# A change to a kernel

A Trainium2 kernel in raw Bass. Each change is traced through the code before it is run; then its result is given, and at the end why.

## The inputs

From the reference program:

~~~python
D_MODEL = 2048
BATCH = 1
SEQ = 256
DEPTH = 1
MLA_HEADS = 8
MLA_Q_RANK = 512
MLA_KV_RANK = 256
MLA_NOPE_DIM = 128
MLA_ROPE_DIM = 64
MLA_V_DIM = 128
MLA_QK_DIM = MLA_NOPE_DIM + MLA_ROPE_DIM
MLA_Q_BLOCK = 128
MOBA_HEADS = 8
MOBA_HEAD_DIM = 128
MOBA_BLOCK = 256
MOBA_TOPK = 3
MOBA_Q_CHUNK = 32
MLA_WIDTH = MLA_HEADS * MLA_V_DIM
MOBA_WIDTH = MOBA_HEADS * MOBA_HEAD_DIM
MIX_WIDTH = MLA_WIDTH + MOBA_WIDTH
IN_SPLITS = (MLA_Q_RANK, MLA_KV_RANK, MLA_ROPE_DIM, MOBA_WIDTH, MOBA_WIDTH, MOBA_WIDTH)
IN_PROJ_DIM = sum(IN_SPLITS)
FFN_DIM = 5632
ROPE_THETA = 10000.0
NORM_EPS = 1e-6
NEG_INF = -1e30
kernel_name = "hymba_mla_moba_macaron_block"
_drawn_inputs = setup_inputs
def setup_inputs(seed: int = 0) -> dict:
    key = jax.random.key(seed)
    ks = jax.random.split(key, 24)
    def w(k, fan_in, fan_out):
        return jax.random.normal(k, (DEPTH, fan_in, fan_out), jnp.float32) * fan_in ** -0.5
    def g(k, n):
        return 1.0 + 0.02 * jax.random.normal(k, (DEPTH, n), jnp.float32)
    return {
        "x": jax.random.normal(ks[0], (BATCH, SEQ, D_MODEL), jnp.float32),
        "ffn1_pre_g": g(ks[1], D_MODEL),
        "ffn1_w_gate": w(ks[2], D_MODEL, FFN_DIM),
        "ffn1_w_up": w(ks[3], D_MODEL, FFN_DIM),
        "ffn1_w_down": w(ks[4], FFN_DIM, D_MODEL),
        "ffn1_post_g": g(ks[5], D_MODEL),
        "mix_pre_g": g(ks[6], D_MODEL),
        "w_in": w(ks[7], D_MODEL, IN_PROJ_DIM),
        "mla_q_norm_g": g(ks[8], MLA_Q_RANK),
        "mla_kv_norm_g": g(ks[9], MLA_KV_RANK),
        "mla_w_uq": w(ks[10], MLA_Q_RANK, MLA_HEADS * MLA_QK_DIM),
        "mla_w_ukv": w(ks[11], MLA_KV_RANK, MLA_HEADS * (MLA_NOPE_DIM + MLA_V_DIM)),
        "mla_out_g": g(ks[12], MLA_WIDTH),
        "moba_out_g": g(ks[13], MOBA_WIDTH),
        "w_out": w(ks[14], MIX_WIDTH, D_MODEL),
        "mix_post_g": g(ks[15], D_MODEL),
        "ffn2_pre_g": g(ks[16], D_MODEL),
        "ffn2_w_gate": w(ks[17], D_MODEL, FFN_DIM),
        "ffn2_w_up": w(ks[18], D_MODEL, FFN_DIM),
        "ffn2_w_down": w(ks[19], FFN_DIM, D_MODEL),
        "ffn2_post_g": g(ks[20], D_MODEL),
    }
def setup_inputs(seed=0):
    import zlib
    import numpy as np
    out = dict(_drawn_inputs(seed))
    spreads = {}
    factors = {'ffn1_pre_g': 3.056,
     'ffn1_post_g': 4.423,
     'mla_q_norm_g': 6.387,
     'mla_kv_norm_g': 4.056,
     'mla_out_g': 22.667,
     'moba_out_g': 21.73,
     'mix_post_g': 10.629,
     'ffn2_pre_g': 19.875,
     'ffn2_post_g': 35.069}
    for name, (base, spread) in spreads.items():
        noise = np.random.default_rng([zlib.crc32(name.encode()), seed]).standard_normal(out[name].shape)
        drawn = base * np.exp(spread * noise) if base else spread * noise
        out[name] = __import__('jax').numpy.asarray(drawn.astype(out[name].dtype))
    for name, factor in factors.items():
        out[name] = (out[name] * factor).astype(out[name].dtype)
    return out
~~~

## The kernel

This version passes the check below. Parts that the changes do not touch are left out, as marked.

~~~python
from collections import namedtuple
from contextlib import ExitStack
import numpy as np
import concourse.bass as bass
from concourse import mybir
P = 128
TILES = 2
TOKENS = P * TILES
D = 2048
DC = D // P
FFN = 5632
FB = 256
N_FB = FFN // FB
FC = FFN // P
HEADS = 8
HD = 128
ROPE = 64
Q_RANK, KV_RANK = 512, 256
QC, KVC = Q_RANK // P, KV_RANK // P
BANK = 512
RAW = 4
PIECE = 2048
EPS = 1e-6
MASKED = -1e30
MOBA_SCALE = float(HD) ** -0.5
MLA_SCALE = float(HD + ROPE) ** -0.5
IN_BLOCKS, UQ_BLOCKS, UKV_BLOCKS, OUT_BLOCKS = 8, 4, 4, 4
LAT = KV_RANK + ROPE
UQ_WIDTH = 2 * (HD + ROPE)
GU1 = 0
DOWN1 = GU1 + 4 * N_FB
# ... lines 32 to 38 stand in the diff
HALF = FC // 2
B_GU1 = 0
B_IN = B_GU1 + N_FB
B_UQ = B_IN + IN_BLOCKS
B_UKV = B_UQ + UQ_BLOCKS
B_OUT = B_UKV + UKV_BLOCKS
# ... lines 45 to 48 left out
T_QK = T_CQ + 1
T_UQ = T_QK + 4
T_UKV = T_UQ + UQ_BLOCKS
T_GU2 = T_UKV + UKV_BLOCKS
K_GU1 = T_GU1
K_QK, K_UQ, K_UKV, K_GU2 = T_QK - 1, T_UQ - 1, T_UKV - 1, T_GU2 - 1
G_Q, G_KV = 4 * DC, 4 * DC + QC
G_ROWS = 4 * DC + QC + KVC
MOBA_TAB, MLA_TAB = 3 * HD // 2, 3 * ROPE // 2
(R_PRE1, R_POST1, R_PRE_MIX, R_KV, R_Q, R_MOBA, R_MLA, R_POST_MIX, R_PRE2, R_POST2) = range(10)
# ... lines 59 to 64 left out
def piece(first, i=0, step=0):
    return Piece(first + step * i, first % RAW, first // RAW + (step // RAW) * i, first % 2)
def build_layer(nc, x, xT_in, stream, gains, post_gains, rope, out):
    ctx = ExitStack()
    with ctx:
        def sb(name, shape, dt=F32, stack=ctx):
            return stack.enter_context(nc.sbuf_tensor(name, shape, dt))
        def sem(name):
            return ctx.enter_context(nc.semaphore(name))
        rows = sb("rows", [P, TILES, D])
        raw = sb("raw", [P, RAW, PIECE])
        w_hi = sb("w_hi", [P, 2, PIECE], F32R)
        w_lo = sb("w_lo", [P, 2, PIECE], F32R)
        gain_row = sb("gain_row", [P, D])
        ident = sb("ident", [P, P])
        mask = sb("mask", [P, 2 * P])
        gain_in = sb("gain_in", [G_ROWS, P])
        gain = sb("gain", [P, G_ROWS])
        tab = sb("tab", [P, TILES, MOBA_TAB + MLA_TAB])
        probs = sb("probs", [P, 2, 3 * P])
        sumsq = sb("sumsq", [P, TILES, 4])
        var = sb("var", [P, 10, TILES])
        rs = sb("rs", [P, 10, TILES])
        minus_half = sb("minus_half", [P, TILES])
        peak = sb("peak", [P, 2, TILES])
        shift = sb("shift", [P, 2, TILES])
        total = sb("total", [P, 2, TILES])
        rtotal = sb("rtotal", [P, 2, TILES])
        with ExitStack() as s:
            act_hi = sb("act_hi", [P, DC, TOKENS], F32R, s)
            act_lo = sb("act_lo", [P, DC, TOKENS], F32R, s)
        q2T = sb("q2T", [P, HEADS, TOKENS])
        k2T = sb("k2T", [P, HEADS, TOKENS])
        q2pT = sb("q2pT", [ROPE, HEADS, TOKENS])
# ... lines 99 to 104 stand in the diff
        k2pT = sb("k2pT", [ROPE, TOKENS])
        tab_r = sb("tab_r", [P, TILES, MOBA_TAB])
# ... lines 107 to 118 left out
            xT = sb("xT", [P, DC, TOKENS], F32, s)
# ... lines 120 to 123 left out
        masked = sb("masked", [P, 2, 3 * P])
        probsT = sb("probsT", [P, 2, 3 * P])
        sb("lat_pad", [P, 128])
        turn_in = sb("turn_in", [P, TILES, BANK])
        rot_a = sb("rot_a", [P, BANK])
# ... lines 129 to 131 left out
        banks = ctx.enter_context(nc.psum_tensor("banks", [P, 8, BANK], F32))
# ... lines 133 to 137 left out
        raw_landed = [sem(f"raw_landed{s}") for s in range(RAW)]
# ... lines 139 to 143 left out
        hi_ready = sem("hi_ready")
        lo_ready = sem("lo_ready")
        hid_hi_ready = sem("hid_hi_ready")
        piece_used = sem("piece_used")
        tile0_done = sem("tile0_done")
        rows_ready = sem("rows_ready")
        quad_turned = sem("quad_turned")
        act_hi_ready = sem("act_hi_ready")
        act_ready = sem("act_ready")
        squared = sem("squared")
        var_ready = sem("var_ready")
        rs_ready = sem("rs_ready")
        silu_ready = sem("silu_ready")
        taken = sem("taken")
        turned = sem("turned")
        kept = sem("kept")
        tab_scaled = sem("tab_scaled")
        rot_step = sem("rot_step")
# ... lines 162 to 168 stand in the diff
        shifted = sem("shifted")
        probs_ready = sem("probs_ready")
        probs_turned = sem("probs_turned")
        probs_kept = sem("probs_kept")
        head_ready = sem("head_ready")
        totalled = sem("totalled")
        head_out = sem("head_out")
        x_dram = x.rearrange("b (t p) d -> p (b t) d", p=P)
        out_dram = out.rearrange("b (t p) d -> p (b t) d", p=P)
        def cut(t, slot, chunks, width):
            return t[:, slot, 0:chunks * width].rearrange("p (c n) -> p c n", c=chunks)
        def result(block, t):
            return banks[:, 2 * (block % 2) + t, :]
        def tile_of(t):
            return slice(t * P, (t + 1) * P)
        def quarter(k):
# ... lines 185 to 196 stand in the diff
            def raw_free(pc):
                if not (isinstance(pc.index, int) and pc.index < RAW):
                    sp.wait_ge(lo_ready, pc.index - RAW + 1)
            def load(pc, width=PIECE):
                raw_free(pc)
                sp.dma_start(raw[:, pc.slot, 0:width], stream[:, bass.ds(pc.index, 1), 0:width]
                             .rearrange("p o n -> p (o n)")).then_inc(raw_landed[pc.slot], 16)
            def load_from(first, end):
                with sp.Fori(0, (end - first) // RAW) as i:
                    for n in range(RAW):
                        load(piece(first + n, i, RAW))
# ... lines 208 to 216 stand in the diff
                load(piece(IN + n), 4 * LAT)
            load_from(IN + 4, IN + 12)
            load_gain_row(1, 4)
# ... lines 220 to 227 stand in the diff
            for k in range(4):
                for t in range(TILES):
                    sp.wait_ge(rows_ready, 24 + 2 * k + t + 1)
                    sp.dma_start(out_dram[:, t, quarter(k)], rows[:, t, quarter(k)]).then_inc(stored, 16)
            sp.wait_ge(stored, 16 * 4 * TILES)
# ... lines 233 to 269 left out
        def _(act):
            def take_high(pc, width=PIECE):
                act.wait_ge(raw_landed[pc.slot], 16 * (pc.fills + 1))
                if not (isinstance(pc.index, int) and pc.index < 2):
                    act.wait_ge(piece_used, pc.index - 1)
                nc.scalar.activation(w_hi[:, pc.split, 0:width], raw[:, pc.slot, 0:width], ACT.Copy)\
                  .then_inc(hi_ready, 1)
            def turn_high(turn, k):
                if turn == 0:
                    act.wait_ge(xT_landed[k], 16)
                else:
# ... lines 281 to 287 stand in the diff
                if squares[0]:
                    act.wait_ge(squared, squares[0])
                nc.scalar.activation(scratch, of, ACT.Square, accum_out=sumsq[:, tile, col:col + 1])\
                  .then_inc(squared, 1)
                squares[0] += 1
# ... lines 293 to 295 left out
            def silu_block(stage, b):
                first = B_GU1 if stage == GU1 else B_GU2
                if not (isinstance(b, int) and b == 0):
                    act.wait_ge(taken, 2 * first + 2 * b)
                job = R_PRE1 if stage == GU1 else R_PRE2
                return first, job
            def gate(stage, b, parity):
                first, job = silu_block(stage, b)
                for t in range(TILES):
                    nc.scalar.activation(silu[:, t, :], result(parity, t)[:, 0:FB], ACT.Silu,
                                         scale=rs[:, job, t:t + 1]).then_inc(silu_ready, 1)
            def keep_hidden(stage, b):
                first = T_GU1 if stage == GU1 else T_GU2
                act.wait_ge(turned, first + b + 1)
# ... lines 310 to 323 stand in the diff
                take_high(piece(stage + 3))
                act.wait_ge(rs_ready, (R_PRE1 if stage == GU1 else R_PRE2) + 1)
# ... lines 326 to 394 left out
            def mix_in():
# ... lines 396 to 409 left out
                nc.scalar.copy(k2pT[:, :], banks[0:ROPE, 7, 0:TOKENS]).then_inc(kept, 1)
# ... lines 411 to 417 left out
                with act.Fori(0, 2) as n:
                    for e in range(2):
                        for i in range(4):
                            take_high(piece(IN + 12 + 4 * e + i, n, 8))
# ... lines 422 to 471 stand in the diff
                        act.wait_ge(tile0_done, FC + n + 1)
                    else:
# ... lines 474 to 485 stand in the diff
                    square_out(n - 1)
                    take_high(piece(OUT + 4 * n + 2))
                    take_high(piece(OUT + 4 * n + 3))
                take_high(piece(GU2))
                square_out(OUT_BLOCKS - 1)
                take_high(piece(GU2 + 1))
# ... lines 492 to 497 stand in the diff
            gate_up(GU1, 0)
            down(GU1, DOWN1)
# ... lines 500 to 510 left out
        def _(dve):
            def take_low(pc, width=PIECE):
                dve.wait_ge(hi_ready, pc.index + 1)
                nc.vector.tensor_tensor(w_lo[:, pc.split, 0:width], raw[:, pc.slot, 0:width],
                                        w_hi[:, pc.split, 0:width], ALU.subtract).then_inc(lo_ready, 1)
            def turn_low(turn, k):
                for j in range(4):
                    c = 4 * k + j
# ... lines 519 to 526 stand in the diff
                    dve.wait_ge(turned, turns + b)
                for t in range(TILES):
                    dve.wait_ge(silu_ready, b * 2 + (2 * turns_before(stage) + t + 1))
                    nc.vector.scalar_tensor_tensor(
                        out=hid[:, t, :], in0=result(parity, t)[:, FB:], scalar=rs[:, job, t:t + 1],
                        in1=silu[:, t, :], op0=ALU.mult, op1=ALU.mult).then_inc(taken, 1)
            def turns_before(stage):
                return 0 if stage == GU1 else N_FB
            def add_residual(job, turn, second_piece=None):
                for k in range(4):
                    for t in range(TILES):
                        if k == 0 and t == 0:
                            dve.wait_ge(rs_ready, job + 1)
                            dve.wait_ge(y_scaled, scaled_parts[job])
                        nc.vector.scalar_tensor_tensor(
                            out=rows[:, t, quarter(k)], in0=scaled[:, t, quarter(k)], scalar=rs[:, job, t:t + 1],
                            in1=rows[:, t, quarter(k)], op0=ALU.mult, op1=ALU.add).then_inc(rows_ready, 1)
                    if turn is not None and k >= 1:
                        turn_low(turn, k - 1)
                    if turn is not None and k == 1:
                        take_low(*second_piece)
                if turn is not None:
# ... lines 549 to 556 stand in the diff
                multiply_hidden(stage, 0, 0)
                take_low(piece(stage + 6))
# ... lines 559 to 565 left out
            def take_low_down(pc, n, hid_base):
                dve.wait_ge(hi_ready, pc.index + 1)
# ... lines 568 to 685 left out
            def split_q2(j):
                dve.wait_ge(piece_used, UQ + j + 1)
                dve.wait_ge(turned, T_UQ + j)
                for t in range(TILES):
                    if t == 1:
                        dve.wait_ge(taken, 2 * (B_UQ + j) + 1)
# ... lines 692 to 695 left out
                    a, b, to = rotate(to, of[:, :, HD:].rearrange("p h (a d) -> p h a d", a=2),
                                      tab_q[:, t, :], 2, ROPE // 2)
# ... lines 698 to 707 stand in the diff
                                            of[:, :, 0:HD], rs[:, R_KV, t:t + 1], None, ALU.mult)
                    nc.vector.tensor_scalar(v2[:, t, 2 * j * HD:(2 * j + 2) * HD].rearrange("p (h n) -> p h n", h=2),
                                            of[:, :, HD:], rs[:, R_KV, t:t + 1], None, ALU.mult).then_inc(taken, 1)
            def latent_up():
                uq_width = QC * 2 * (HD + ROPE)
                dve.wait_ge(rs_ready, R_Q + 1)
                for t in range(TILES):
                    nc.vector.tensor_scalar(tab_q[:, t, :], tab[:, t, MOBA_TAB:], rs[:, R_Q, t:t + 1],
                                            None, ALU.mult).then_inc(tab_scaled, 1)
# ... lines 717 to 720 left out
                split_q2(0)
                take_low(piece(UQ + 2), uq_width)
# ... lines 723 to 780 stand in the diff
                    take_low(piece(OUT + 4 * n + 1))
                    scale_out(n - 1)
# ... lines 783 to 786 left out
            def scale_out(n):
                for t in range(TILES):
# ... lines 789 to 801 stand in the diff
            scale_down(1, 4)
            add_residual(R_POST1, 1, (piece(IN + 1), 4 * LAT))
            mix_in()
            latent_up()
# ... lines 806 to 811 stand in the diff
            add_residual(R_POST2, None)
        @block.tensor
        def _(pe):
            def three_passes(out_ap, hi, lo, rhs_hi, rhs_lo, start, stop, chain=False):
                nc.tensor.matmul(out_ap, hi, rhs_hi, start=start, stop=False, skip_group_check=chain)
                nc.tensor.matmul(out_ap, hi, rhs_lo, start=False, stop=False, skip_group_check=chain)
# ... lines 818 to 839 stand in the diff
                        mm = three_passes(result(parity, t)[:, 0:width], act_hi[:, c, tile_of(t)],
                                          act_lo[:, c, tile_of(t)], rhs_hi[:, j, :], rhs_lo[:, j, :],
                                          start=(c == 0), stop=(c == DC - 1))
                mm.then_inc(piece_used, 1)
# ... lines 844 to 951 left out
            def latent_block(pc, blk, first, chunks, rhs, width):
                pe.wait_ge(lo_ready, pc.index + 1)
                pe.wait_ge(taken, 2 * blk - 2)
                rhs_hi, rhs_lo = rhs
                for c in range(chunks):
                    for t in range(TILES):
                        mm = three_passes(result(blk, t)[:, 0:width], lat_hi[:, first + c, tile_of(t)],
                                          lat_lo[:, first + c, tile_of(t)], rhs_hi[:, c, :], rhs_lo[:, c, :],
                                          start=(c == 0), stop=(c == chunks - 1))
                return mm
# ... lines 962 to 971 left out
            def turn_k2(j):
                pe.wait_ge(taken, 2 * (B_UKV + j) + 2)
                pe.wait_ge(kept, K_UKV + j)
                for t in range(TILES):
                    for h in range(2):
                        mm = nc.tensor.transpose(banks[:, 4 + t, tile_of(h)], turn_in[:, t, tile_of(h)], ident[:, :])
                mm.then_inc(turned, 1)
            def latent_up():
                width = 2 * (HD + ROPE)
                for j in range(UQ_BLOCKS):
                    pc = piece(UQ + j)
                    rhs = [cut(w, pc.split, QC, width) for w in (w_hi, w_lo)]
                    latent_block(pc, B_UQ + j, 0, QC, rhs, width).then_inc(piece_used, 1)
# ... lines 985 to 1001 stand in the diff
                for t, at in ((0, slice(0, P)), (1, slice(P, 3 * P))):
                    keys = slice(0, (t + 1) * P)
                    if u < HEADS:
                        mm = nc.tensor.matmul(s[:, at], qkT[:, h, tile_of(t)], qkT[:, HEADS + h, keys],
                                              start=True, stop=True)
                    else:
                        nc.tensor.matmul(s[:, at], q2T[:, h, tile_of(t)], k2T[:, h, keys], start=True, stop=False)
                        mm = nc.tensor.matmul(s[:, at], q2pT[:, h, tile_of(t)], k2pT[:, keys], start=False, stop=True)
                mm.then_inc(scores_ready, 1)
            def turn_probs(u):
                a = u % 2
                pe.wait_ge(probs_ready, u + 1)
                if u >= 2:
                    pe.wait_ge(probs_kept, u - 1)
                for n in range(3):
                    mm = nc.tensor.transpose(banks[:, 2 + a, tile_of(n)], probs[:, a, tile_of(n)], ident[:, :])
                mm.then_inc(probs_turned, 1)
            def weigh_values(u):
                a, h = u % 2, u % HEADS
                values = v1 if u < HEADS else v2
                cols = slice(h * HD, (h + 1) * HD)
                pe.wait_ge(probs_kept, u + 1)
                if u >= 2:
                    pe.wait_ge(head_out, u - 1)
                nc.tensor.matmul(banks[:, 4 + a, 0:P], probsT[:, a, 0:P], values[:, 0, cols], start=True, stop=True)
                nc.tensor.matmul(banks[:, 4 + a, P:2 * P], probsT[:, a, P:2 * P], values[:, 0, cols],
                                 start=True, stop=False)
# ... lines 1029 to 1049 stand in the diff
                        if n_turn is not None:
                            pe.wait_ge(act_ready, DC * n_turn + 4 * i + j + 1)
                        for t in range(TILES):
                            mm = chunk(j, t)
                    mm.then_inc(piece_used, 1)
                else:
                    if n_turn is not None:
                        pe.wait_ge(act_ready, DC * (n_turn + 1))
                    for t in range(TILES):
                        for j in range(4):
# ... lines 1060 to 1071 stand in the diff
                        if i == 0 and n >= 2:
                            pe.wait_ge(squared, 16 + 2 * (n - 1))
# ... lines 1074 to 1094 left out
    return np.concatenate(parts, axis=1).astype(np.float32)
def lay_out_weights(w):
    stream = np.zeros((P, PIECES, PIECE), np.float32)
    def put(first, a):
        groups, cols, chunks, _, width = a.shape
        a = a.transpose(3, 1, 0, 2, 4).reshape(P, cols * groups, chunks * width)
        stream[:, first:first + cols * groups, 0:chunks * width] = a
    def cut_up(m, chunks, width):
        rows, cols = m.shape
        return m.reshape(rows // (chunks * P), chunks, P, cols // width, width).transpose(0, 3, 1, 2, 4)
    for n, gu, dn in ((1, GU1, DOWN1), (2, GU2, DOWN2)):
        gate, up = (cut_up(w[f"ffn{n}_w_{k}"][0], 4, FB) for k in ("gate", "up"))
        put(gu, np.concatenate([gate, up], axis=4))
        put(dn, cut_up(w[f"ffn{n}_w_down"][0], 2, D // 2))
    w_in = w["w_in"][0]
    rest = Q_RANK + LAT
    put(IN, cut_up(w_in[:, Q_RANK:rest], 4, LAT))
# ... lines 1112 to 1126 stand in the diff
        "x_turned": np.ascontiguousarray(x[0].reshape(TOKENS, DC, P).transpose(2, 1, 0)),
        "weights": lay_out_weights(w),
# ... lines 1129 to 1136 left out
    ins = {f"in_{n}": a for n, a in arrays.items()}
    return run_bass_kernel_spmd(nc, [ins], core_ids=[0]).results[0]["out_rows"]
~~~

## The check

Each version is built for the chip and then run in the instruction-level simulator with its race detector on. The run must end, and the outputs must be finite and agree with the reference within bounds. A version can fail by a data race, a semaphore race, a deadlock, NaN or inf, wrong values, a read of memory that it has not written, or a refusal by the build. The simulator fills memory that was never written with NaN and refuses most reads of bytes that still belong to an earlier tile.

## Change 1, to the kernel above

~~~diff
--- before.py
+++ after.py
@@ -32,7 +32,7 @@
 IN = DOWN1 + FC
 UQ = IN + 4 * IN_BLOCKS
 UKV = UQ + UQ_BLOCKS
-OUT = UKV + UKV_BLOCKS // 2
+OUT = UKV + UKV_BLOCKS
 GU2 = OUT + 4 * OUT_BLOCKS
 DOWN2 = GU2 + 4 * N_FB
 PIECES = DOWN2 + FC
@@ -99,6 +99,9 @@
         v2 = sb("v2", [P, TILES, HEADS * HD])
         with ExitStack() as s:
             hidT = sb("hidT", [P, FC, TOKENS], F32, s)
+        with ExitStack() as s:
+            mix_hi = sb("mix_hi", [P, DC // 2, TOKENS], F32R, s)
+            mix_lo = sb("mix_lo", [P, DC // 2, TOKENS], F32R, s)
         qkT = sb("qkT", [P, 2 * HEADS, TOKENS])
         v1 = sb("v1", [P, TILES, HEADS * HD])
         heads = sb("heads", [P, TILES, D])
@@ -162,7 +165,9 @@
         pe_rows = sem("pe_rows")
         lat_hi_ready = sem("lat_hi_ready")
         lat_ready = sem("lat_ready")
-        kv_half = sem("kv_half")
+        first_landed = sem("first_landed")
+        first_hi_ready = sem("first_hi_ready")
+        first_lo_ready = sem("first_lo_ready")
         y_scaled = sem("y_scaled")
         scores_ready = sem("scores_ready")
         peaked = sem("peaked")
@@ -185,12 +190,15 @@
             return slice(k * BANK, (k + 1) * BANK)
         def down_banks(half, t):
             return ((6, 0), (2, 4))[half][t]
-        def turn_bank(k, j):
-            return (6, 4)[k % 2] + j // 2
-        def turn_at(k, j):
-            return banks[:, turn_bank(k, j), (j % 2) * TOKENS:(j % 2 + 1) * TOKENS]
+        def turn_at(turn, k, j):
+            bank = ((0, 0, 4, 6) if turn == 2 else (6, 4, 6, 4))[k] + j // 2
+            return banks[:, bank, (j % 2) * TOKENS:(j % 2 + 1) * TOKENS]
+        def act_split(turn, c):
+            if turn == 2 and c < DC // 2:
+                return mix_hi[:, c, :], mix_lo[:, c, :]
+            return act_hi[:, c, :], act_lo[:, c, :]
         def turned_chunk(turn, c):
-            return xT[:, c, :] if turn == 0 else turn_at(c // 4, c % 4)
+            return xT[:, c, :] if turn == 0 else turn_at(turn, c // 4, c % 4)
         block = ctx.enter_context(nc.Block())
         @block.sync
         def _(sp):
@@ -208,9 +216,13 @@
             def load_gain_row(n, uses):
                 sp.wait_ge(y_scaled, uses)
                 sp.dma_start(gain_row[:, :], post_gains[n, :].partition_broadcast(P)).then_inc(gain_row_landed, 16)
+            sp.dma_start(raw[:, 0, 0:PIECE // 2], stream[:, 0, 0:PIECE // 2]).then_inc(first_landed, 16)
             for n in range(RAW):
-                load(piece(n))
+                if n:
+                    load(piece(n))
                 sp.dma_start(xT[:, 4 * n:4 * n + 4, :], xT_in[:, 4 * n:4 * n + 4, :]).then_inc(xT_landed[n], 16)
+                if n == 0:
+                    sp.dma_start(raw[:, 0, PIECE // 2:], stream[:, 0, PIECE // 2:]).then_inc(raw_landed[0], 16)
             sp.dma_start(rows[:, :, :], x_dram).then_inc(rows_landed, 16)
             load_from(RAW, IN)
             for n in range(4):
@@ -220,8 +232,8 @@
             load_from(IN + 12, UQ)
             for n in range(UQ_BLOCKS):
                 load(piece(UQ + n), QC * UQ_WIDTH)
-            load(piece(UKV))
-            load(piece(UKV + 1))
+            for n in range(UKV_BLOCKS):
+                load(piece(UKV + n), KVC * BANK)
             load_from(OUT, GU2 + 4)
             load_gain_row(2, 4 + 2 * OUT_BLOCKS)
             load_from(GU2 + 4, PIECES)
@@ -281,7 +293,7 @@
                     act.wait_ge(quad_turned, 4 * (turn - 1) + k + 1)
                 for j in range(4):
                     c = 4 * k + j
-                    nc.scalar.activation(act_hi[:, c, :], turned_chunk(turn, c), ACT.Copy,
+                    nc.scalar.activation(act_split(turn, c)[0], turned_chunk(turn, c), ACT.Copy,
                                          scale=gain[:, DC * turn + c:DC * turn + c + 1]).then_inc(act_hi_ready, 1)
             squares = [0]
             def square(of, scratch, tile, col):
@@ -310,14 +322,19 @@
                 nc.scalar.copy(hidT[:, bass.ds(2 * b, 2), :],
                                banks[:, 4, :].rearrange("p (c n) -> p c n", c=2)).then_inc(kept, 1)
             def gate_up(stage, turn):
-                if turn == 0:
-                    take_high(piece(stage))
                 turn_high(turn, 0)
                 if turn == 0:
+                    act.wait_ge(raw_landed[0], 16)
+                    nc.scalar.activation(w_hi[:, 0, PIECE // 2:], raw[:, 0, PIECE // 2:], ACT.Copy)\
+                      .then_inc(hi_ready, 1)
                     take_high(piece(stage + 1))
                 turn_high(turn, 1)
-                take_high(piece(stage + 2))
-                turn_high(turn, 2)
+                if turn == 0:
+                    turn_high(turn, 2)
+                    take_high(piece(stage + 2))
+                else:
+                    take_high(piece(stage + 2))
+                    turn_high(turn, 2)
                 turn_high(turn, 3)
                 act.wait_ge(rows_landed, 16)
                 square_rows()
@@ -422,50 +439,69 @@
                         keep_qk(2 * n + e)
                 for i in range(4):
                     take_high(piece(IN + 28 + i))
+            def take_high_half(pc, half):
+                cols = slice(half * PIECE // 2, (half + 1) * PIECE // 2)
+                if half == 0:
+                    act.wait_ge(raw_landed[pc.slot], 16 * (pc.fills + 1))
+                    act.wait_ge(piece_used, pc.index - 1)
+                ins = nc.scalar.activation(w_hi[:, pc.split, cols], raw[:, pc.slot, cols], ACT.Copy)
+                if half == 1:
+                    ins.then_inc(hi_ready, 1)
             def latent_up():
                 uq_width = QC * 2 * (HD + ROPE)
-                take_high(piece(UQ), uq_width)
-                take_high(piece(UQ + 1), uq_width)
-                take_high(piece(UQ + 2), uq_width)
+                for j in range(UQ_BLOCKS):
+                    take_high(piece(UQ + j), uq_width)
                 keep_q2(0)
-                take_high(piece(UQ + 3), uq_width)
+                take_high(piece(UKV), KVC * BANK)
                 keep_q2(1)
-                take_high(piece(UKV))
+                take_high(piece(UKV + 1), KVC * BANK)
                 keep_q2(2)
-                take_high(piece(UKV + 1))
+                take_high(piece(UKV + 2), KVC * BANK)
                 keep_q2(3)
+                take_high(piece(UKV + 3), KVC * BANK)
                 keep_k2(0)
                 take_high(piece(OUT))
                 keep_k2(1)
+                exponentials(0)
                 keep_k2(2)
-                take_high(piece(OUT + 1))
+                exponentials(1)
+                keep_probs(0)
                 keep_k2(3)
+            def exponentials(u):
+                a = u % 2
+                scale = MOBA_SCALE if u < HEADS else MLA_SCALE
+                act.wait_ge(shifted, u + 1)
+                if u >= 2:
+                    act.wait_ge(probs_turned, u - 1)
+                    act.wait_ge(totalled, u - 1)
+                nc.scalar.activation(probs[:, a, 0:P], masked[:, a, 0:P], ACT.Exp, bias=shift[:, a, 0:1],
+                                     scale=scale, accum_out=total[:, a, 0:1])
+                nc.scalar.activation(probs[:, a, P:], masked[:, a, P:], ACT.Exp, bias=shift[:, a, 1:2],
+                                     scale=scale, accum_out=total[:, a, 1:2]).then_inc(probs_ready, 1)
+            def keep_probs(u):
+                a = u % 2
+                act.wait_ge(probs_turned, u + 1)
+                if u >= 2:
+                    act.wait_ge(head_ready, u - 1)
+                nc.scalar.copy(probsT[:, a, :], banks[:, 2 + a, 0:3 * P]).then_inc(probs_kept, 1)
+            def square_heads(half, t):
+                act.wait_ge(head_out, (half + 1) * HEADS)
+                square(heads[:, t, half * D // 2:(half + 1) * D // 2], rot_a[:, :].bitcast(BF16), t, half)
             def attention():
-                for u in range(2 * HEADS + 1):
+                for u in range(2, 2 * HEADS + 1):
                     if u < 2 * HEADS:
-                        a = u % 2
-                        scale = MOBA_SCALE if u < HEADS else MLA_SCALE
-                        act.wait_ge(shifted, u + 1)
-                        if u >= 2:
-                            act.wait_ge(probs_turned, u - 1)
-                            act.wait_ge(totalled, u - 1)
-                        nc.scalar.activation(probs[:, a, 0:P], masked[:, a, 0:P], ACT.Exp, bias=shift[:, a, 0:1],
-                                             scale=scale, accum_out=total[:, a, 0:1])
-                        nc.scalar.activation(probs[:, a, P:], masked[:, a, P:], ACT.Exp, bias=shift[:, a, 1:2],
-                                             scale=scale, accum_out=total[:, a, 1:2]).then_inc(probs_ready, 1)
-                    if u >= 1:
-                        a = (u - 1) % 2
-                        act.wait_ge(probs_turned, u)
-                        if u >= 3:
-                            act.wait_ge(head_ready, u - 2)
-                        nc.scalar.copy(probsT[:, a, :], banks[:, 2 + a, 0:3 * P]).then_inc(probs_kept, 1)
-                    if u == HEADS + 3:
-                        square_heads(1, HEADS)
-                square_heads(0, 2 * HEADS)
-            def square_heads(half, done):
-                act.wait_ge(head_out, done)
-                for t in range(TILES):
-                    square(heads[:, t, half * D // 2:(half + 1) * D // 2], rot_a[:, :].bitcast(BF16), t, 1 - half)
+                        exponentials(u)
+                    keep_probs(u - 1)
+                    if u in (3, 4):
+                        take_high_half(piece(OUT + 1), u - 3)
+                    if u in (HEADS + 1, HEADS + 2):
+                        square_heads(0, u - HEADS - 1)
+                    if u == HEADS + 5:
+                        turn_high(2, 0)
+                    if u == HEADS + 7:
+                        turn_high(2, 1)
+                for t in range(TILES):
+                    square_heads(1, t)
             def square_out(n):
                 for t in range(TILES):
                     if t == 0:
@@ -474,12 +510,10 @@
                         act.wait_ge(piece_used, OUT + 4 * n + 4)
                     square(result(n, t), junk[:, 0:BANK], t, n)
             def mix_out():
-                turn_high(2, 0)
-                turn_high(2, 1)
                 take_high(piece(OUT + 2))
                 turn_high(2, 2)
+                take_high(piece(OUT + 3))
                 turn_high(2, 3)
-                take_high(piece(OUT + 3))
                 for n in range(1, OUT_BLOCKS):
                     take_high(piece(OUT + 4 * n))
                     take_high(piece(OUT + 4 * n + 1))
@@ -492,6 +526,9 @@
             act.dma_start(gain_in[:, :], gains).then_inc(gains_landed, 16)
             act.dma_start(tab[:, :, :], rope.rearrange("(t p) n -> p t n", p=P)).then_inc(tab_landed, 16)
             act.dma_start(gain_row[:, :], post_gains[0, :].partition_broadcast(P)).then_inc(gain_row_landed, 16)
+            act.wait_ge(first_landed, 16)
+            nc.scalar.activation(w_hi[:, 0, 0:PIECE // 2], raw[:, 0, 0:PIECE // 2], ACT.Copy)\
+              .then_inc(first_hi_ready, 1)
             act.wait_ge(gains_turned, 1)
             nc.scalar.copy(gain[:, :], banks[:, 7, 256:256 + G_ROWS]).then_inc(gains_kept, 1)
             act.wait_ge(gains_kept, 1)
@@ -519,8 +556,8 @@
                     if j % 2 == 0:
                         dve.wait_ge(act_hi_ready, DC * turn + c + 2)
                     nc.vector.scalar_tensor_tensor(
-                        out=act_lo[:, c, :], in0=turned_chunk(turn, c), scalar=gain[:, DC * turn + c:DC * turn + c + 1],
-                        in1=act_hi[:, c, :], op0=ALU.mult, op1=ALU.subtract).then_inc(act_ready, 1)
+                        out=act_split(turn, c)[1], in0=turned_chunk(turn, c),
+                        scalar=gain[:, DC * turn + c:DC * turn + c + 1], in1=act_split(turn, c)[0], op0=ALU.mult, op1=ALU.subtract).then_inc(act_ready, 1)
             def multiply_hidden(stage, b, parity):
                 blocks, turns, job = ((B_GU1, T_GU1, R_PRE1) if stage == GU1 else (B_GU2, T_GU2, R_PRE2))
                 if not (isinstance(b, int) and b == 0):
@@ -549,8 +586,6 @@
                     turn_low(turn, 3)
             scaled_parts = {R_POST1: 4, R_POST_MIX: 4 + 2 * OUT_BLOCKS, R_POST2: 8 + 2 * OUT_BLOCKS}
             def gate_up(stage):
-                for i in range(2, 4):
-                    take_low(piece(stage + i))
                 dve.wait_ge(rs_ready, (R_PRE1 if stage == GU1 else R_PRE2) + 1)
                 take_low(piece(stage + 4))
                 take_low(piece(stage + 5))
@@ -698,10 +733,7 @@
                     rotate_done(a, b, to, 10 + 2 * j + t + 1).then_inc(taken, 1)
             def split_kv2(j):
                 dve.wait_ge(turned, T_UKV + j)
-                if j % 2 == 0:
-                    dve.wait_ge(kv_half, j // 2 + 1)
-                else:
-                    dve.wait_ge(piece_used, UKV + j // 2 + 1)
+                dve.wait_ge(piece_used, UKV + j + 1)
                 for t in range(TILES):
                     of = result(j, t).rearrange("p (h n) -> p h n", h=2)
                     nc.vector.tensor_scalar(turn_in[:, t, 0:2 * HD].rearrange("p (h n) -> p h n", h=2),
@@ -723,58 +755,83 @@
                 split_q2(1)
                 take_low(piece(UQ + 3), uq_width)
                 split_q2(2)
-                take_low(piece(UKV))
+                take_low(piece(UKV), KVC * BANK)
                 split_q2(3)
-                take_low(piece(UKV + 1))
+                take_low(piece(UKV + 1), KVC * BANK)
                 split_kv2(0)
+                take_low(piece(UKV + 2), KVC * BANK)
                 split_kv2(1)
+                take_low(piece(UKV + 3), KVC * BANK)
+                mask_scores(0)
+                split_kv2(2)
                 take_low(piece(OUT))
-                split_kv2(2)
+                mask_scores(1)
                 split_kv2(3)
-                take_low(piece(OUT + 1))
+            def mask_scores(u):
+                a = u % 2
+                scale = MOBA_SCALE if u < HEADS else MLA_SCALE
+                s = banks[:, 6 + a, :]
+                dve.wait_ge(scores_ready, u + 1)
+                if u >= 2:
+                    dve.wait_ge(probs_ready, u - 1)
+                nc.vector.tensor_tensor_reduce(
+                    out=masked[:, a, 0:P], in0=s[:, 0:P], in1=mask[:, P:], scale=1.0, scalar=3 * MASKED,
+                    op0=ALU.add, op1=ALU.max, accum_out=peak[:, a, 0:1])
+                nc.vector.tensor_tensor_reduce(
+                    out=masked[:, a, P:], in0=s[:, P:3 * P], in1=mask[:, :], scale=1.0, scalar=3 * MASKED,
+                    op0=ALU.add, op1=ALU.max, accum_out=peak[:, a, 1:2]).then_inc(peaked, 1)
+                dve.wait_ge(peaked, u + 1)
+                nc.vector.tensor_scalar(shift[:, a, :], peak[:, a, :], -scale, None, ALU.mult)\
+                  .then_inc(shifted, 1)
+            def divide_head(u):
+                a = u % 2
+                at = u * HD
+                dve.wait_ge(probs_ready, u + 1)
+                nc.vector.reciprocal(rtotal[:, a, :], total[:, a, :]).then_inc(totalled, 1)
+                dve.wait_ge(totalled, u + 1)
+                dve.wait_ge(head_ready, u + 1)
+                for t in range(TILES):
+                    ins = nc.vector.tensor_scalar(heads[:, t, at:at + HD], banks[:, 4 + a, tile_of(t)],
+                                                  rtotal[:, a, t:t + 1], None, ALU.mult)
+                ins.then_inc(head_out, 1)
+            def take_low_half(pc, half):
+                cols = slice(half * PIECE // 2, (half + 1) * PIECE // 2)
+                dve.wait_ge(hi_ready, pc.index + 1)
+                ins = nc.vector.tensor_tensor(w_lo[:, pc.split, cols], raw[:, pc.slot, cols],
+                                              w_hi[:, pc.split, cols], ALU.subtract)
+                if half == 1:
+                    ins.then_inc(lo_ready, 1)
+            def scale_heads(k):
+                for t in range(TILES):
+                    nc.vector.tensor_scalar(heads[:, t, quarter(k)], heads[:, t, quarter(k)],
+                                            rs[:, R_MOBA if k < 2 else R_MLA, t:t + 1], None, ALU.mult)\
+                      .then_inc(rows_ready, 1)
             def attention():
-                for u in range(2 * HEADS + 2):
+                for u in range(2, 2 * HEADS + 2):
                     if u < 2 * HEADS:
-                        a = u % 2
-                        scale = MOBA_SCALE if u < HEADS else MLA_SCALE
-                        s = banks[:, a, :]
-                        dve.wait_ge(scores_ready, u + 1)
-                        if u >= 2:
-                            dve.wait_ge(probs_ready, u - 1)
-                        nc.vector.tensor_tensor_reduce(
-                            out=masked[:, a, 0:P], in0=s[:, 0:P], in1=mask[:, P:], scale=1.0, scalar=3 * MASKED,
-                            op0=ALU.add, op1=ALU.max, accum_out=peak[:, a, 0:1])
-                        nc.vector.tensor_tensor_reduce(
-                            out=masked[:, a, P:], in0=s[:, P:3 * P], in1=mask[:, :], scale=1.0, scalar=3 * MASKED,
-                            op0=ALU.add, op1=ALU.max, accum_out=peak[:, a, 1:2]).then_inc(peaked, 1)
-                        dve.wait_ge(peaked, u + 1)
-                        nc.vector.tensor_scalar(shift[:, a, :], peak[:, a, :], -scale, None, ALU.mult)\
-                          .then_inc(shifted, 1)
-                    if u >= 2:
-                        v = u - 2
-                        a = v % 2
-                        at = (D // 2 if v < HEADS else 0) + (v % HEADS) * HD
-                        dve.wait_ge(probs_ready, v + 1)
-                        nc.vector.reciprocal(rtotal[:, a, :], total[:, a, :]).then_inc(totalled, 1)
-                        dve.wait_ge(totalled, v + 1)
-                        dve.wait_ge(head_ready, v + 1)
-                        for t in range(TILES):
-                            ins = nc.vector.tensor_scalar(heads[:, t, at:at + HD], banks[:, 4 + a, tile_of(t)],
-                                                          rtotal[:, a, t:t + 1], None, ALU.mult)
-                        ins.then_inc(head_out, 1)
+                        mask_scores(u)
+                    if u == 2 * HEADS:
+                        turn_low(2, 1)
+                    divide_head(u - 2)
+                    if u in (5, 6):
+                        take_low_half(piece(OUT + 1), u - 5)
+                    if u == HEADS + 3:
+                        dve.wait_ge(rs_ready, R_MOBA + 1)
+                        dve.wait_ge(head_out, HEADS)
+                        scale_heads(0)
+                    if u == HEADS + 4:
+                        scale_heads(1)
+                    if u == HEADS + 6:
+                        turn_low(2, 0)
             def mix_out():
                 dve.wait_ge(rs_ready, R_MLA + 1)
                 dve.wait_ge(head_out, 2 * HEADS)
-                for k in range(4):
-                    for t in range(TILES):
-                        job = R_MLA if k < 2 else R_MOBA
-                        nc.vector.tensor_scalar(heads[:, t, quarter(k)], heads[:, t, quarter(k)],
-                                                rs[:, job, t:t + 1], None, ALU.mult).then_inc(rows_ready, 1)
-                    if k >= 1:
-                        turn_low(2, k - 1)
+                scale_heads(2)
+                scale_heads(3)
+                take_low(piece(OUT + 2))
+                turn_low(2, 2)
+                take_low(piece(OUT + 3))
                 turn_low(2, 3)
-                take_low(piece(OUT + 2))
-                take_low(piece(OUT + 3))
                 dve.wait_ge(gain_row_landed, 32)
                 for n in range(1, OUT_BLOCKS):
                     take_low(piece(OUT + 4 * n))
@@ -789,13 +846,20 @@
                     dve.wait_ge(squared, 16 + 2 * n + t + 1)
                     nc.vector.tensor_tensor(scaled[:, t, quarter(n)], result(n, t), gain_row[:, quarter(n)],
                                             ALU.mult).then_inc(y_scaled, 1)
+            dve.wait_ge(first_hi_ready, 1)
+            nc.vector.tensor_tensor(w_lo[:, 0, 0:PIECE // 2], raw[:, 0, 0:PIECE // 2], w_hi[:, 0, 0:PIECE // 2],
+                                    ALU.subtract).then_inc(first_lo_ready, 1)
             dve.wait_ge(gains_kept, 1)
-            take_low(piece(GU1))
             turn_low(0, 0)
+            dve.wait_ge(hi_ready, 1)
+            nc.vector.tensor_tensor(w_lo[:, 0, PIECE // 2:], raw[:, 0, PIECE // 2:], w_hi[:, 0, PIECE // 2:],
+                                    ALU.subtract).then_inc(lo_ready, 1)
             take_low(piece(GU1 + 1))
             turn_low(0, 1)
             turn_low(0, 2)
+            take_low(piece(GU1 + 2))
             turn_low(0, 3)
+            take_low(piece(GU1 + 3))
             gate_up(GU1)
             down(GU1, DOWN1, 2, 1)
             take_low(piece(IN), 4 * LAT)
@@ -806,6 +870,8 @@
             attention()
             mix_out()
             add_residual(R_POST_MIX, 3, (piece(GU2 + 1),))
+            take_low(piece(GU2 + 2))
+            take_low(piece(GU2 + 3))
             gate_up(GU2)
             down(GU2, DOWN2, 26, 3)
             scale_down(1, 28)
@@ -818,22 +884,30 @@
                 return nc.tensor.matmul(out_ap, lo, rhs_hi, start=False, stop=stop, skip_group_check=chain)
             def turn(n_turn, k):
                 source = heads if n_turn == 2 else rows
-                if k >= 2:
+                if n_turn != 2 and k >= 2:
                     pe.wait_ge(act_ready, DC * n_turn + 4 * (k - 1))
+                if n_turn == 2 and k == 1:
+                    pe.wait_ge(act_ready, DC * n_turn + 4)
                 for t in range(TILES):
                     pe.wait_ge(rows_ready, 8 * (n_turn - 1) + 2 * k + t + 1)
                     for j in range(4):
                         c = 4 * k + j
-                        mm = nc.tensor.transpose(turn_at(k, j)[:, tile_of(t)],
+                        mm = nc.tensor.transpose(turn_at(n_turn, k, j)[:, tile_of(t)],
                                                  source[:, t, c * P:(c + 1) * P], ident[:, :])
                 mm.then_inc(quad_turned, 1)
             def dense_piece(pc, i, blk, parity, width=BANK, n_turn=None):
-                pe.wait_ge(lo_ready, pc.index + 1)
+                halves = isinstance(pc.index, int) and pc.index == 0
+                if halves:
+                    pe.wait_ge(first_lo_ready, 1)
+                else:
+                    pe.wait_ge(lo_ready, pc.index + 1)
                 if i == 0 and not (isinstance(blk, int) and blk in (B_GU1, B_GU1 + 1)):
                     pe.wait_ge(taken, blk * 2 - 2)
                 rhs_hi, rhs_lo = cut(w_hi, pc.split, 4, width), cut(w_lo, pc.split, 4, width)
                 for j in range(4):
                     c = 4 * i + j
+                    if halves and j == 2:
+                        pe.wait_ge(lo_ready, 1)
                     if n_turn is not None:
                         pe.wait_ge(act_ready, DC * n_turn + c + 1)
                     for t in range(TILES):
@@ -985,17 +1059,20 @@
                     if j >= 1:
                         turn_q2(j - 1)
                 for j in range(UKV_BLOCKS):
-                    pc = piece(UKV + j // 2)
-                    rhs = [cut(w, pc.split, KVC, 2 * BANK)[:, :, quarter(j % 2)] for w in (w_hi, w_lo)]
-                    mm = latent_block(pc, B_UKV + j, QC, KVC, rhs, BANK)
-                    mm.then_inc(piece_used if j % 2 else kv_half, 1)
+                    pc = piece(UKV + j)
+                    rhs = [cut(w, pc.split, KVC, BANK) for w in (w_hi, w_lo)]
+                    latent_block(pc, B_UKV + j, QC, KVC, rhs, BANK).then_inc(piece_used, 1)
+                    if j >= 2:
+                        scores(j - 2)
                     if j == 0:
                         turn_q2(UQ_BLOCKS - 1)
                     else:
                         turn_k2(j - 1)
+                turn_probs(0)
+                scores(2)
                 turn_k2(UKV_BLOCKS - 1)
             def scores(u):
-                s = banks[:, u % 2, :]
+                s = banks[:, 6 + u % 2, :]
                 if u >= 2:
                     pe.wait_ge(peaked, u - 1)
                 h = u % HEADS
@@ -1029,21 +1106,25 @@
                 nc.tensor.matmul(banks[:, 4 + a, P:2 * P], probsT[:, a, 2 * P:], values[:, 1, cols],
                                  start=False, stop=True).then_inc(head_ready, 1)
             def attention():
-                pe.wait_ge(kept, K_GU2)
-                pe.wait_ge(taken, 2 * B_OUT)
-                for u in range(2 * HEADS + 2):
-                    if u < 2 * HEADS:
+                for u in range(2, 2 * HEADS + 2):
+                    if u == HEADS:
+                        pe.wait_ge(kept, K_GU2)
+                    if 2 < u < 2 * HEADS:
                         scores(u)
-                    if 1 <= u <= 2 * HEADS:
+                    if u <= 2 * HEADS:
                         turn_probs(u - 1)
-                    if u >= 2:
-                        weigh_values(u - 2)
+                    weigh_values(u - 2)
+                    if u == HEADS + 4:
+                        turn(2, 0)
+                    if u == HEADS + 7:
+                        turn(2, 1)
             def out_piece(pc, i, n, n_turn=None):
                 pe.wait_ge(lo_ready, pc.index + 1)
                 rhs_hi, rhs_lo = cut(w_hi, pc.split, 4, BANK), cut(w_lo, pc.split, 4, BANK)
                 def chunk(j, t):
                     c = 4 * i + j
-                    return three_passes(result(n, t), act_hi[:, c, tile_of(t)], act_lo[:, c, tile_of(t)],
+                    hi, lo = act_split(2, c)
+                    return three_passes(result(n, t), hi[:, tile_of(t)], lo[:, tile_of(t)],
                                         rhs_hi[:, j, :], rhs_lo[:, j, :], start=(c == 0), stop=(c == DC - 1))
                 if i < 3:
                     for j in range(4):
@@ -1060,12 +1141,12 @@
                             mm = chunk(j, t)
                         mm.then_inc(piece_used if t else tile0_done, 1)
             def mix_out():
-                turn(2, 0)
-                turn(2, 1)
-                out_piece(piece(OUT), 0, 0, 2)
+                pe.wait_ge(act_ready, 2 * DC + DC // 2)
+                out_piece(piece(OUT), 0, 0)
                 turn(2, 2)
+                out_piece(piece(OUT + 1), 1, 0)
                 turn(2, 3)
-                for i in range(1, 4):
+                for i in range(2, 4):
                     out_piece(piece(OUT + i), i, 0, 2)
                 for n in range(1, OUT_BLOCKS):
                     for i in range(4):
@@ -1112,15 +1193,16 @@
     put(IN + 4, cut_up(w_in[:, 0:Q_RANK], 4, BANK))
     put(IN + 8, cut_up(w_in[:, rest:], 4, BANK))
     put(UQ, cut_up(w["mla_w_uq"][0], QC, UQ_WIDTH))
-    put(UKV, cut_up(w["mla_w_ukv"][0], KVC, 2 * BANK))
-    put(OUT, cut_up(w["w_out"][0], 4, BANK))
+    put(UKV, cut_up(w["mla_w_ukv"][0], KVC, BANK))
+    w_out = w["w_out"][0]
+    put(OUT, cut_up(np.concatenate([w_out[D // 2:], w_out[:D // 2]]), 4, BANK))
     return stream
 def kernel(**inputs):
     import concourse.bacc as bacc
     from concourse.bass_utils import run_bass_kernel_spmd
     w = {name: np.asarray(a) for name, a in inputs.items()}
     x = np.ascontiguousarray(w["x"])
-    gains = [w[n][0] for n in ("ffn1_pre_g", "mix_pre_g", "mla_out_g", "moba_out_g", "ffn2_pre_g",
+    gains = [w[n][0] for n in ("ffn1_pre_g", "mix_pre_g", "moba_out_g", "mla_out_g", "ffn2_pre_g",
                                "mla_q_norm_g", "mla_kv_norm_g")]
     arrays = {
         "x": x,
~~~

### Trace

1. Hunks in order.
- Constants: `OUT = UKV + UKV_BLOCKS`, so IN=132, UQ=164, UKV=168, OUT=172, GU2=188, DOWN2=276, PIECES=320.
- SBUF: `mix_hi`, `mix_lo` sit in a stack that closes before `qkT`.
- Semaphores: `kv_half` goes; `first_landed`, `first_hi_ready`, `first_lo_ready` come.
- `turn_at` takes a turn; turn 2 uses banks 0, 0, 4, 6. `act_split` sends turn-2 chunks 0-7 to `mix_*`.
- Sync: piece 0 is loaded in halves; UKV is four pieces.
- ACT: `gate_up`, `latent_up` and `attention` are reordered; `exponentials(0/1)` and `keep_probs(0)` move among the `keep_k2` calls.
- DVE: the same kind of interleaving; `mask_scores(0/1)` move among the `split_kv2` calls, and scores are read from banks 6 and 7.
- PE: scores 0-2 and `turn_probs(0)` move into `latent_up`; the two waits that opened `attention` are replaced by `kept` at `u == HEADS`.
- Host: `w_out` halves and the two output gains are swapped.

2. Piece numbering. `load_from(OUT, GU2 + 4)` covers 172..192, five groups of four, and 172 % 4 = 0. UKV pieces 168..171 each raise `piece_used`, and `split_kv2` waits `UKV + j + 1`. `take_high(UKV+2)` waits `piece_used` 169, which is latent block 0. Width KVC*BANK = 1024 matches `cut_up(..., KVC, BANK)`. The numbering agrees.

3. Split piece 0. ACT converts columns 0:1024 after `first_landed` and the rest after `raw_landed[0]` 16. DVE subtracts each half after `first_hi_ready` 1 and `hi_ready` 1. PE waits `first_lo_ready` for chunks 0-1 and `lo_ready` 1 at `j == 2`. Raw slot 0 is refilled only after `lo_ready` 1, raised by the later subtract. Piece 2's high part waits for `piece_used` 1. Each access has its wait.

4. Do `mix_*` bytes collide with `qkT`? `mix_hi` and `mix_lo` are 8 KiB each and `qkT` is 16 KiB, opened after that stack closed, so they can share bytes. `qkT` is last read by `scores(7)`. ACT writes `mix_hi` at u=13 after `quad_turned`, raised by `turn(2, 0)`, which PE issues at u=12. The Trainium skill's TensorE page states that matmuls start and complete in program order, so that increment covers `scores(7)`. Closed by `act.wait_ge(quad_turned, ...)`.

5. Head order. `at = u * HD` puts MoBA heads in columns 0..1023; `w_out[D // 2:]` comes first, and `moba_out_g` precedes `mla_out_g`. `square_heads(half, t)` writes column `half`: MoBA in column 0 as with the old `1 - half` for half 1. `scale_heads` uses R_MOBA for k < 2. These agree.

6. Turn 2 inside attention. `turn(2, 0)` waits rows_ready 9 and 10, from `scale_heads(0)` at DVE u=11. `turn(2, 1)` at u=15 waits act_ready 36, from `turn_low(2, 0)` at DVE u=14, whose `divide_head(12)` needs `weigh_values(12)`, issued at PE u=14. No cycle. Banks 0 and 1 are no longer score banks. `out_piece(OUT)` follows act_ready 40, after both quads were taken.

7. Scores in banks 6 and 7: can an older reader remain? PE order is latent 0, `turn_q2(3)`; latent 1, `turn_k2(0)`; latent 2, `scores(0)`, `turn_k2(1)`; latent 3, `scores(1)`, `turn_k2(2)`; then `turn_probs(0)`, `scores(2)`, `turn_k2(3)`. `turn_k2(0)` waits `kept` K_UKV, so the q2 keeps come first. The `keep_q2` bodies are left out, but this wait covers them if their increment follows their reads.

8. Can `turn_probs(0)` meet a live latent result? It writes `banks[:, 2 + a, tile_of(n)]`, n = 0..2, so bank 2 columns 0:384. Its only wait at u=0 is `pe.wait_ge(probs_ready, u + 1)`. `result(block, t)` is `banks[:, 2 * (block % 2) + t, :]`. B_UKV = 22+8+4 = 34, so latent block 3 is block 37, odd, in banks 2 and 3. Its reader is DVE `split_kv2(3)`, taking `result(3, 0)` from bank 2.

9. What orders that read before the transpose?
- `probs_ready` 1 comes from `exponentials(0)`, on ACT after `keep_k2(1)`. It needs `shifted` 1 from `mask_scores(0)`.
- DVE order is `mask_scores(0)`, `split_kv2(2)`, `take_low(OUT)`, `mask_scores(1)`, `split_kv2(3)`. `shifted` 1 therefore precedes the read and says nothing about it.
- PE's previous wait is in `turn_k2(2)`: `taken` 2*36+2 = 74, which is `split_kv2(2)`. The wait for 76 is in `turn_k2(3)`, two calls after `turn_probs(0)`.
- From the other side, `split_kv2(3)` waits `turned` T_UKV+3, raised by `turn_k2(2)`, the very call before `turn_probs(0)`.

The read is thus released just as PE reaches the overwrite, and no semaphore joins the two. The Trainium skill's PSUM page says a TensorE write and a VectorE read of one bank and quadrant together raise a collision and spoil the read. The removed `pe.wait_ge(taken, 2 * B_OUT)` used to order this: 2*38 = 76.

10. The other removed wait, `pe.wait_ge(kept, K_GU2)`, now comes only at u=8. At u=2 PE issues `turn_probs(1)` (probs_ready 2) and `weigh_values(0)`, which writes bank 4 columns 0:256 after `probs_kept` 1. `turn_k2(3)` placed the last k2 block in `banks[:, 4 + t, ...]`. ACT order is `exponentials(1)`, `keep_probs(0)`, `keep_k2(3)`, so neither semaphore implies that `keep_k2(3)` has read bank 4. The body of `keep_k2` is left out, but `turn_k2`'s `kept` wait shows it empties those banks. This is a second unordered pair of the same kind.

11. Does it hang before that? `scores(0)` needs latent 2, whose `taken` wait of 70 is `split_kv2(0)`, ahead of `mask_scores(0)` on DVE. `take_low(OUT)` needs `take_high(OUT)`, which needs piece_used 171, latent 2. `keep_probs(0)` needs `turn_probs(0)`, which waits on nothing later on ACT. No cycle, so the run reaches step 9.

12. Weighing. The start-up split, the aliasing and the head swap close on printed waits. At least two PSUM pairs stay open on every schedule: bank 2 between `turn_probs(0)` and `split_kv2(3)`, met first, then bank 4 between `weigh_values(0)` and `keep_k2(3)`. Wrong k2 or v2 values could follow, but the unordered access comes first. The forecast is a data race reported on PSUM bank 2.

Verdict before the run: it fails with a data race (chance of passing: 4 in 100).

### Result

The version failed with a data race.

~~~text
PsumBankConflict: PSUM bank conflict (core 0): DVE READ(banks) and the earlier PE WRITE(banks) both use PSUM bank 2, partitions 0-31, and nothing orders them: the earlier instruction is PE instruction #4306 and engine DVE is only synchronized with PE instructions through #4303.
Prior Instruction I-4599 :  PE Matmult out=[dt.float32@banks_set+1280:[[4096, 128], [1, 128]]] in=[dt.float32@ident_set:[[128, 128], [1, 128]], dt.float32@probs_set+256:[[768, 128], [1, 128]]] start_tensor_calc=True stop_tensor_calc=True is_transpose=True tile_size=(128, 128) tile_position=(0, 0)  update:S[probs_turned]++1
Current Instruction I-2180 : DVE TensorScalarPtr wait:S[piece_used]>=172 out=[dt.float32@turn_in_set:[[1024, 128], [1, 256]]] in=[dt.float32@banks_set+1024:[[4096, 128], [256, 2], [1, 128]], dt.float32@rs_set+6:[[20, 128], [1, 1]]] op0=AluOpType.mult reverse0=False op1=AluOpType.bypass reverse1=False apply_transpose=False is_tensor_scalar_addr=False is_scalar_tensor_tensor=False is_tensor_tensor_scan=False negate_second_output=False 
~~~

## Trying a fix

Steps 8 and 9 found it: `turn_probs(0)` is PE #4306 at offset 1280, bank 2, and `split_kv2(3)` is the DVE read at 1024, synchronized through #4303. PE needs `taken` 76 there; step 10's bank 4 pair needs `kept` K_GU2 before `weigh_values(0)`.

~~~diff
--- before.py
+++ after.py
@@ -1069,4 +1069,5 @@
                     else:
                         turn_k2(j - 1)
+                pe.wait_ge(taken, 2 * B_OUT)
                 turn_probs(0)
                 scores(2)
@@ -1107,7 +1108,6 @@
                                  start=False, stop=True).then_inc(head_ready, 1)
             def attention():
+                pe.wait_ge(kept, K_GU2)
                 for u in range(2, 2 * HEADS + 2):
-                    if u == HEADS:
-                        pe.wait_ge(kept, K_GU2)
                     if 2 < u < 2 * HEADS:
                         scores(u)
~~~

`taken` 76 follows both bank reads of `split_kv2(3)`, which needs only PE work up to `turn_k2(2)`, so no cycle forms. `kept` K_GU2 follows `keep_k2(3)`, which needs `turn_probs(0)` and likely `turn_k2(3)`, both already issued; it also still covers `scores(8)`. No tile or count changes. The remaining risk is a hidden fault behind the first, in left-out lines such as the storage under `masked`, which is now written earlier. Chance of passing: 85 in 100.

The patched version passed the check.

The run confirms that no conflict, deadlock or wrong value remains in the check; the patched version was not run on a chip. The patch cures the fault. It gives up the overlap of `turn_probs(0)` and `scores(2)` with `split_kv2(3)`, and of `turn_probs(1)` with `keep_k2(3)`. The `kept` wait could stand between `turn_probs(1)` and `weigh_values(0)`. That hunk was not tested alone, and its reason rests on the left-out body of `keep_k2`.

## Why change 1 failed

The PSUM rule decides it: the Trainium skill's PSUM page says that a TensorE write and a VectorE or ScalarE access of one bank and quadrant must not overlap. Before the change, `pe.wait_ge(taken, 2 * B_OUT)` and `pe.wait_ge(kept, K_GU2)` stood ahead of all of attention and covered both banks.

A chip can be harmed: the page reports an error notification and wrong data in a colliding read, and an earlier write would also replace v2 or k2 inputs.

The trace in hindsight. The forecast was right, by the real cause. Steps 8 and 9 decided it, and they hold.

Step 10's second pair, in bank 4, was not reported, since the run stopped first. It rests on the left-out body of `keep_k2`. The patched version orders it by waiting for `kept` K_GU2 before the attention loop, so its run does not show whether the check would have reported it. Step 7 leans likewise on left-out `keep_q2` bodies. Step 11's claim of no cycle is not contradicted: the failing run got as far as the conflict, and the patched version ran to the end.

To carry over. When a phase is interleaved with the end of the one before and its opening waits are removed or moved, list the PSUM banks each early write enters and find, on the writing engine, the wait that covers the last reader of each, directly or through other engines. A semaphore raised after an earlier instruction of the reading engine does not cover a later one.
